# Two gated FFNs around a retention and latent-attention mixer, final norm

A Trainium2 kernel in Tile, and a series of changes to it. Each change is traced through the code, then its result is given.

The kernel runs one transformer layer on 1024 rows: a gated FFN, a mixer that joins retention and low-rank attention, a second gated FFN and a final norm. The FFN matrix products use seven block products instead of eight, and each fp32 operand is split into a high and a low part so that three `F32R` matmuls on TensorE make one product. `gate_up` walks the list `steps` under `tc.manual_schedule()` while DMAs on `nc.sync` fetch weights and store hidden sums to `hid` and weight sums to `wdt` in DRAM. `down` reads these back through `rawd` and `wd`, and it spreads the remaining entries of `rest` over its own steps. Tracked dependencies and slot releases order the engines, and pools opened on the left and the right share SBUF as two stacks.

## The inputs

The reference program's inputs, by name, type and shape:

~~~text
x: float32 [1, 1024, 1024]
positions: int32 [1, 1024]
ffn1_norm: float32 [1, 1024]
ffn1_w_gate: float32 [1, 1024, 2816]
ffn1_w_up: float32 [1, 1024, 2816]
ffn1_w_down: float32 [1, 2816, 1024]
mix_norm: float32 [1, 1024]
w_in: float32 [1, 1024, 2464]
q_norm: float32 [1, 256]
w_uq: float32 [1, 256, 768]
kv_norm: float32 [1, 128]
w_ukv: float32 [1, 128, 1024]
ret_decay_fwd: float32 [1, 8]
ret_decay_bwd: float32 [1, 8]
w_o: float32 [1, 1024, 1024]
ffn2_norm: float32 [1, 1024]
ffn2_w_gate: float32 [1, 1024, 2816]
ffn2_w_up: float32 [1, 1024, 2816]
ffn2_w_down: float32 [1, 2816, 1024]
final_norm: float32 [1024]
~~~

## The kernel

This version passes the check below. Parts that the changes do not touch are left out, as marked.

~~~python
import math
from contextlib import ExitStack
import numpy as np
import concourse.bass as bass
import concourse.tile as tile
from concourse import mybir
from concourse.bass_utils import run_bass_kernel_spmd
from concourse.masks import make_identity
from concourse._compat import with_exitstack
F32 = mybir.dt.float32
F32R = mybir.dt.float32r
BF16 = mybir.dt.bfloat16
I32 = mybir.dt.int32
AF = mybir.ActivationFunctionType
ALU = mybir.AluOpType
AX = mybir.AxisListType
PSUM = bass.MemoryType.PSUM
P = 128
S = 1024
NT = S // P
D = 1024
ND = D // P
DFF = 2816
NF = DFF // P
HA, HR, HD = 8, 8, 64
QL, KVL, RD = 256, 128, 32
QH = HD + RD
NC0 = QL + KVL + RD
C = 256
NCK = S // C
EPS = 1e-6
SCALE = QH ** -0.5
THETA = 10000.0
NROPE = 32
def _pieces(x, n, bits=8):
    out = []
    for _ in range(n - 1):
        m, e = math.frexp(x)
        c = math.ldexp(math.floor(m * 2 ** bits), e - bits)
        out.append(c)
        x -= c
    out.append(float(np.float32(x)))
    return out
def gap(pool, kb):
    pool.tile([P, kb * 256], F32, name="gap")
def fill_up(pool, size):
    pool.tile([P, size // 4], F32, name="fill", bufs=1)
class Layer:
    def __init__(self, ctx, tc):
        self.tc, self.nc, self.ctx, self.tctx = tc, tc.nc, ctx, ExitStack()
    def split(self, src, hi, lo, eng=None, scale=1.0):
        nc = self.nc
        eng = eng or nc.vector
        if scale == 1.0:
            nc.scalar.copy(out=hi, in_=src)
        else:
            nc.scalar.activation(out=hi, in_=src, func=AF.Copy, scale=scale)
        if scale == 1.0:
            eng.tensor_tensor(out=lo, in0=src, in1=hi.bitcast(F32), op=ALU.subtract)
        else:
            nc.vector.scalar_tensor_tensor(out=lo, in0=src, scalar=scale, in1=hi.bitcast(F32),
                                     op0=ALU.mult, op1=ALU.subtract)
    def rsqrt(self, pool, ss, mult, k, tag, later=False):
        v = self.nc.vector
        a = pool.tile([P, 4, k], F32, name=tag)
        x, y, t, w = (a[:, i] for i in range(4))
        ops = [
            lambda: v.tensor_scalar(out=x, in0=ss, scalar1=mult, scalar2=EPS,
                                    op0=ALU.mult, op1=ALU.add),
            lambda: v.tensor_scalar(out=t.bitcast(I32), in0=x.bitcast(I32), scalar1=1,
                                    scalar2=None, op0=ALU.logical_shift_right),
            lambda: v.tensor_scalar(out=y.bitcast(I32), in0=t.bitcast(I32), scalar1=-1.0,
                                    scalar2=float(0x5F3759DF), op0=ALU.mult, op1=ALU.add),
            lambda: v.tensor_scalar(out=w, in0=x, scalar1=-0.5, scalar2=None, op0=ALU.mult)]
        for _ in range(3):
            if k == 1:
                ops.append(lambda: v.scalar_tensor_tensor(out=t, in0=y, scalar=y, in1=w,
                                                          op0=ALU.mult, op1=ALU.mult))
            else:
                ops.append(lambda: v.tensor_tensor(out=t, in0=y, in1=y, op=ALU.mult))
                ops.append(lambda: v.tensor_tensor(out=t, in0=t, in1=w, op=ALU.mult))
            ops.append(lambda: v.scalar_tensor_tensor(out=y, in0=t, scalar=1.5, in1=y,
                                                      op0=ALU.add, op1=ALU.mult))
        if later:
            return y, ops
        for f in ops:
            f()
        return y
    def mm3(self, out, l, r, start, stop):
        mm = self.nc.tensor.matmul
        mm(out, l[0], r[0], start=start, stop=False)
        mm(out, l[0], r[1], start=False, stop=False)
        mm(out, l[1], r[0], start=False, stop=stop)
    def row_squares(self, pool, t, junk):
        nc = self.nc
        s2 = pool.tile([P, 2], F32, name="s2")
# ... lines 97 to 100 left out
        ss = pool.tile([P, 1], F32, name="ss")
        nc.vector.tensor_tensor(out=ss, in0=s2[:, 0:1], in1=s2[:, 1:2], op=ALU.add)
        return ss
    def norm_parts(self, gbc, alloc, x, early):
        nc, v = self.nc, self.nc.vector
        xns, rs, chains = {}, {}, {}
        def some(k):
            for c in sorted(chains):
                for f in chains[c][:k]:
                    f()
                del chains[c][:k]
        def stats(c, later=False):
            if early:
                junk = [self.ps.tile([P, S], F32, name="mm") for _ in range(2)]
# ... lines 115 to 117 left out
            ss = self.small.tile([P, 2], F32, name="ss2", bufs=4)
            for i in range(2):
                nc.scalar.activation(out=junk[i], in_=self.h[:, 2 * c + i, :], func=AF.Square,
                                     accum_out=ss[:, i:i + 1])
            rs[c], chains[c] = self.rsqrt(self.small, ss, 1.0 / D, 2, "rs2", later=True)
            if not later:
                some(99)
        def scale(c, half):
            for f in chains.pop(c, ()):
                f()
            if c not in xns:
                xns[c] = alloc()
            xn, hs = xns[c], slice(half * 512, (half + 1) * 512)
            for i in range(2):
                h, r = self.h[:, 2 * c + i, hs], rs[c][:, i:i + 1]
                if half:
                    nc.gpsimd.tensor_tensor(out=xn[:, i, hs], in0=h, in1=gbc[:, hs], op=ALU.mult)
                    v.tensor_scalar(out=xn[:, i, hs], in0=xn[:, i, hs], scalar1=r, scalar2=None,
                                    op0=ALU.mult)
                else:
                    v.scalar_tensor_tensor(out=xn[:, i, hs], in0=h, scalar=r, in1=gbc[:, hs],
                                           op0=ALU.mult, op1=ALU.mult)
                some(1)
        def turn(c, q):
            ps = self.ps.tile([P, 2, 2, P], F32, name="tp")
            for j in range(2):
                dt = 2 * q + j
                for i in range(2):
                    nc.tensor.transpose(ps[:, j, i], xns[c][:, i, dt * P:(dt + 1) * P],
                                        self.ident)
            dst = x[q][:, :, :, 2 * c * P:2 * (c + 1) * P]
            self.split(ps.rearrange("p j i n -> p j (i n)"), dst[:, :, 0], dst[:, :, 1])
            some(3)
        return stats, scale, turn
    def gain_rows(self, pool, gain):
        gbc = pool.tile([P, D], F32, name="gbc", bufs=1)
        self.nc.sync.dma_start(out=gbc, in_=gain.partition_broadcast(P))
        return gbc
    def x_tiles(self, pool):
        return [pool.tile([P, 2, 2, S], F32R, name=f"x{i}") for i in range(ND // 2)]
    @staticmethod
    def x_part(x, dt, cs):
        t = x[dt // 2]
        return t[:, dt % 2, 0, cs], t[:, dt % 2, 1, cs]
    def start(self, x):
        nc, tc = self.nc, self.tc
        keep = self.ctx.enter_context(tc.tile_pool(name="keep", bufs=1))
        fill_up(keep, 480)
        self.small = self.ctx.enter_context(tc.tile_pool(name="small", bufs=2))
        self.ps = self.ctx.enter_context(tc.tile_pool(name="ps", bufs=2, space=PSUM))
        fill_up(self.ctx.enter_context(tc.tile_pool(name="edge", bufs=1, side="right")), 480)
        self.h = self.ctx.enter_context(tc.tile_pool(name="h", bufs=1)).tile([P, NT, D], F32,
                                                                             name="h")
        self.xv = x[0].rearrange("(t p) d -> t p d", p=P)
        dram = self.ctx.enter_context(tc.tile_pool(name="dram", bufs=1,
                                                   space=bass.MemoryType.DRAM))
        self.hid = dram.tile([NF // 2, 7, P, 512], F32, name="hid")
        self.wdt = dram.tile([NF // 2, 4, P, 512], F32, name="wdt")
        self.hres = dram.tile([NT, P, D], F32, name="hres")
        self.load_x(0, 1)
        warm = self.small.tile([P, 1], F32, name="warm", bufs=1)
        nc.vector.memset(warm, 0.0)
        nc.scalar.activation(out=warm, in_=warm, func=AF.Silu)
        self.ident = keep.tile([P, P], F32, name="ident")
        make_identity(nc, self.ident)
    def load_x(self, a, b):
        for t in range(a, b):
            self.nc.sync.dma_start(out=self.h[:, t, :], in_=self.xv[t])
    def ffn(self, gain, wg, wu, wd, first, extra=None):
# ... lines 187 to 189 left out
        if first:
            self.tabs = self.tctx.enter_context(tc.tile_pool(name="tabs", bufs=1))
# ... lines 192 to 194 left out
    def gate_up(self, ctx, gain, wg, wu, wd, first):
        nc, tc, v = self.nc, self.tc, self.nc.vector
        HF = S // 2
        EARLY = 4
        def open_pool(name, bufs=1, side="left"):
            return ctx.enter_context(tc.tile_pool(name=name, bufs=bufs, side=side,
                                                  reuse_waits="tile"))
        epool = open_pool("early")
        early = epool.tile([P, 8, 512], F32, name="early")
# ... lines 204 to 207 left out
        def fetch(n, f):
            raw = raws[n, f] = rpool.tile([P, D], F32, name="raw")
            w = {"g": wg, "u": wu}[n][0]
            nc.sync.dma_start(out=raw.rearrange("p (t n) -> p t n", n=P),
                              in_=w[:, f * P:(f + 1) * P].rearrange("(t p) n -> p t n", p=P))
        h1, h2 = slice(0, 512), slice(512, 1024)
        def combine(f, eng=nc.gpsimd):
            g, u = raws["g", f], raws["u", f]
            s = sums[f] = {k: spool.tile([P, 512], F32, name="s") for k in (1, 3, 2, 4)}
            tt = eng.tensor_tensor
            tt(out=s[1], in0=u[:, h1], in1=u[:, h2], op=ALU.add)
            tt(out=s[2], in0=s[1], in1=g[:, h1], op=ALU.subtract)
            tt(out=s[3], in0=g[:, h1], in1=u[:, h1], op=ALU.subtract)
        def combine4(f, eng=nc.gpsimd):
            s = sums[f]
            eng.tensor_tensor(out=s[4], in0=raws["g", f][:, h2], in1=s[2], op=ALU.subtract)
        def convert(f, k):
            src = (raws["g", f][:, h1] if k == "a11" else raws["g", f][:, h2] if k == "a12" else
                   raws["u", f][:, h2] if k == "a22" else sums[f][k])
            w = wpool.tile([P, 2, 512], F32R, name="gu")
            self.split(src, w[:, 0], w[:, 1])
            wts[f, k] = w
# ... lines 230 to 241 left out
        def take(name):
            i = turns[name] = turns.get(name, -1) + 1
            row, cols = room[name][i % len(room[name])]
            return self.h[:, row, cols]
        banks, kept = {}, {}
        def p1(f):
            banks[f] = [self.ps.tile([P, HF], F32, name="dn")]
            product(banks[f][0], f, "a11", "11", True)
            kept[f, "p1"] = (early[:, 2 * f] if f < EARLY else
                             take("p1"))
            nc.scalar.copy(out=kept[f, "p1"], in_=banks[f][0])
        def p2(f):
            product(banks[f][0], f, "a12", "21", False)
            kept[f, "gate1"] = (early[:, 2 * f + 1] if f < EARLY else
                                take("gate1"))
            nc.scalar.activation(out=kept[f, "gate1"], in_=banks[f][0], func=AF.Silu)
        def add(out, ps, other):
            v.tensor_tensor(out=out, in0=ps, in1=other, op=ALU.add)
        def p6(f):
            b = self.ps.tile([P, HF], F32, name="tp")
            product(b, f, 2, "t2", True)
            kept[f, "u2"] = take("u2")
            add(kept[f, "u2"], b, kept[f, "p1"])
        def p7(f):
            mm = self.ps.tile([P, S], F32, name="mm")
            banks[f] += [mm[:, h1], mm[:, h2]]
            product(banks[f][1], f, 3, "t3", True)
            kept[f, "u3"] = take("u3")
            add(kept[f, "u3"], banks[f][1], kept[f, "u2"])
        def p5(f):
            product(banks[f][2], f, 1, "t1", True)
            kept[f, "up"] = take("up")
            add(kept[f, "up"][:, h2], banks[f][2], kept[f, "u3"])
        def p4(f):
            product(banks[f][1], f, "a22", "t4", False)
            up = kept[f, "up"]
            add(up[:, h1], banks[f][1], kept[f, "u2"])
            v.tensor_tensor(out=up[:, h1], in0=up[:, h1], in1=kept[f, "gate1"], op=ALU.mult)
        def p3(f):
# ... lines 281 to 285 left out
            return [lambda: v.tensor_tensor(out=up[:, h2], in0=up[:, h2], in1=g, op=ALU.mult)]
        def store(f):
            up, m = kept[f, "hidden"], f // 2
            nc.sync.dma_start(out=self.hid[m, f % 2], in_=up[:, h1])
            if f % 2:
                nc.sync.dma_start(out=self.hid[m, 2], in_=up[:, h2])
        def hidden_sums(m):
            e, o = kept.pop((2 * m, "hidden")), kept[2 * m + 1, "hidden"]
            s1, s2 = take("s"), take("s")
            tt = nc.gpsimd.tensor_tensor
            tt(out=s1, in0=e[:, h2], in1=o[:, h2], op=ALU.add)
            tt(out=s2, in0=s1, in1=e[:, h1], op=ALU.subtract)
            tt(out=e[:, h2], in0=e[:, h1], in1=e[:, h2], op=ALU.subtract)
            tt(out=e[:, h1], in0=o[:, h1], in1=s2, op=ALU.subtract)
            return [lambda i=i, s=s: nc.sync.dma_start(out=self.hid[m, i], in_=s)
                    for i, s in ((3, s1), (4, s2), (5, e[:, h2]), (6, e[:, h1]))]
        def fetch_down(m):
            b = kept["down", m] = early[:, 4 * (m % 2):4 * (m % 2) + 4]
            for i in range(2):
                nc.sync.dma_start(out=b[:, 2 * i:2 * i + 2].rearrange("p k n -> p (k n)"),
                                  in_=wd[0][(2 * m + i) * P:(2 * m + i + 1) * P])
        def down_sums(m):
            b = kept.pop(("down", m))
            tt = nc.gpsimd.tensor_tensor
            tt(out=b[:, 0], in0=b[:, 1], in1=b[:, 0], op=ALU.subtract)
            tt(out=b[:, 1], in0=b[:, 3], in1=b[:, 1], op=ALU.subtract)
            tt(out=b[:, 3], in0=b[:, 3], in1=b[:, 0], op=ALU.subtract)
            tt(out=b[:, 2], in0=b[:, 2], in1=b[:, 3], op=ALU.subtract)
            return [lambda i=i, j=j: nc.sync.dma_start(out=self.wdt[m, i], in_=b[:, j])
                    for i, j in ((0, 0), (1, 3), (2, 1), (3, 2))]
        pools = {}
        def x_block(k):
            pools[k] = tc.tile_pool(name=f"x{k}", bufs=1, reuse_waits="tile")
            pool = pools[k].__enter__()
            ctx.push(pools[k])
            X[k] = pool.tile([P, 2, 4, HF], F32R, name=f"x{k}")
        for k in ("11", "21", "t2", "t3", "t1", "t4"):
            x_block(k)
        with tc.tile_pool(name="gbc", bufs=2, reuse_waits="tile") as gpool:
# ... lines 325 to 337 left out
            def stats(t0, n):
                ss = gpool.tile([P, n], F32, name=f"ssn{n}", bufs=2)
                for i in range(n):
                    junk = self.ps.tile([P, S], F32, name="mm")
# ... lines 342 to 344 left out
                for i in range(n):
                    rs[t0 + i] = r[:, i:i + 1]
            def scale(t):
                h, r = self.h[:, t], rs[t]
                v.scalar_tensor_tensor(out=h, in0=h, scalar=r, in1=gbc, op0=ALU.mult, op1=ALU.mult)
            def turn(k, t, src):
                ps = self.ps.tile([P, 4, P], F32, name="tp")
                for j in range(4):
                    nc.tensor.transpose(ps[:, j], src[:, j * P:(j + 1) * P], self.ident)
                dst = X[k][:, :, :, t * P:(t + 1) * P]
                self.split(ps, dst[:, 0], dst[:, 1])
            def minus(o, a, b):
                v.tensor_tensor(out=o, in0=a, in1=b, op=ALU.subtract)
# ... lines 358 to 378 left out
            for t in range(4):
                scale(t + 4)
                minus(lo[:, t, h1], hi[:, t, h1], lo[:, t, h1])
                t2s[t] = gpool.tile([P, 512], F32, name="t2", bufs=4)
# ... lines 383 to 429 left out
        steps += [(p7, EARLY), (p3, EARLY - 1)]
        for f in range(EARLY, NF):
            steps += [(p7, f)] * (f > EARLY) + [(p2, f), (p5, f)] + [(p1, f + 1)] * (f + 1 < NF)
            steps += [(p4, f)] + [(p6, f + 1)] * (f + 1 < NF) + [(p3, f)]
        when = list(range(5, NF, 2))
        with tc.manual_schedule():
            late, due = [], {}
            def at(n, *what):
                due.setdefault(n, []).extend(what)
            def operand(n):
                if n < len(steps):
                    convert(steps[n][1], names[steps[n][0]])
            for n in (0, 1):
                operand(n)
            for n, (g, f) in enumerate(steps):
# ... lines 445 to 447 left out
                late = g(f) or []
                if g is p7 and f + 1 < NF:
                    if f >= EARLY:
                        fetch("u", f + 1)
                    combine(f + 1)
                for c in due.pop(n, ()):
                    c()
                if g is p3:
                    at(n + 1, lambda f=f: store(f))
                    if f % 2 and f + 1 < NF:
                        at(n + 1, lambda n=n, f=f: at(n + 4, *hidden_sums(f // 2)))
                elif g is p5:
                    if f in when:
                        at(n + 2, *down_sums(when.index(f)))
                        if f + 1 == NF:
                            at(n + 1, lambda: fetch_down(len(when)))
                            at(n + 2, lambda: fetch_down(len(when) + 1))
                    if f + 1 < NF:
                        combine4(f + 1)
                    if f + 1 < EARLY:
                        fetch("g", f + 2)
                        fetch("u", f + 2)
                elif g is p4:
                    if f + 1 >= EARLY and f + 2 < NF:
                        fetch("g", f + 2)
                    if f + 1 in when:
                        at(n + 1, lambda f=f: fetch_down(when.index(f + 1)))
        for c in late:
            c()
        stores = hidden_sums(NF // 2 - 1)
        for m in (len(when), len(when) + 1):
            stores += down_sums(m)
        return [lambda: store(NF - 1)] + stores
    def down(self, ctx, wd, first, extra, rest):
        nc, tc = self.nc, self.tc
        v = nc.vector
        tail = not first
        upool = ctx.enter_context(tc.tile_pool(name="u", bufs=1))
        rpool = ctx.enter_context(tc.tile_pool(name="rawd", bufs=3, reuse_waits="tile"))
        wpool = ctx.enter_context(tc.tile_pool(name="wd", bufs=3, reuse_waits="tile"))
        HF, NM = 512, NF // 2
        if tail:
            lpool = ctx.enter_context(tc.tile_pool(name="wl", bufs=NM, reuse_waits="tile"))
        if extra:
            tab = ctx.enter_context(tc.tile_pool(name="tab", bufs=1)).tile([P, 2 * D], F32,
                                                                          name="tab")
        res = self.xv if first else self.hres
        u1, u2, u3 = (upool.tile([P, 4, HF], F32, name=f"u{i}") for i in range(3))
        def quadrant(i, j, t):
            return self.h[:, 4 * i + t, j * HF:(j + 1) * HF]
        def load(m, a, b):
            raw = rpool.tile([P, 2, HF], F32, name="rawd")
            nc.sync.dma_start(out=raw[:, 0], in_=self.hid[m, a])
            if isinstance(b, int):
                src = self.wdt[m, b - 1]
            else:
                r, c = 2 * m + b[0], b[1] * HF
                src = wd[0][r * P:(r + 1) * P, c:c + HF]
            nc.sync.dma_start(out=raw[:, 1], in_=src)
            return raw
        def operands(raw, last):
            w = (lpool if last else wpool).tile([P, 2, 2, HF], F32R, name="wl" if last else "wd")
            self.split(raw.rearrange("p k n -> p (k n)"), w[:, 0].rearrange("p k n -> p (k n)"),
                       w[:, 1].rearrange("p k n -> p (k n)"))
            return w
        def mm(out, w, t, start, stop):
            ts_ = slice(t * P, (t + 1) * P)
            for i, (p, q) in enumerate(((0, 0), (0, 1), (1, 0))):
                nc.tensor.matmul(out, w[:, p, 0, ts_], w[:, q, 1], start=start and i == 0,
                                 stop=stop and i == 2, skip_group_check=True)
        def half_add(out, ps, other):
            v.scalar_tensor_tensor(out=out, in0=ps, scalar=0.5, in1=other, op0=ALU.mult,
                                   op1=ALU.add)
        def add(i, j, t, u):
            q = quadrant(i, j, t)
            nc.gpsimd.tensor_tensor(out=q, in0=q, in1=u[:, t], op=ALU.add)
        def to_quadrant(i, j):
            return lambda t, ps: half_add(quadrant(i, j, t), ps, quadrant(i, j, t))
        def after1(t, ps):
            nc.scalar.activation(out=u1[:, t], in_=ps, func=AF.Copy, scale=0.5)
        def after6(t, ps):
            half_add(u2[:, t], ps, u1[:, t])
            add(0, 1, t, u2)
            add(1, 0, t, u2)
        def after7(t, ps):
            half_add(u3[:, t], ps, u2[:, t])
            add(1, 1, t, u3)
# ... lines 535 to 546 left out
        def fetch(upto):
            while todo_load and len(todo_split) - len(todo_load) < upto:
                n, m = todo_load.pop(0)
                loads[n, m] = load(m, *passes[n][2:4])
        def prepare(n, m):
            while (n, m) not in ready:
                fetch(2)
                k = todo_split.pop(0)
                ready[k] = operands(loads.pop(k), tail and k[0] == last)
        seq = [(n, m) for n in range(last + 1 - tail) for m in range(NM)]
        with tc.manual_schedule():
            fetch(3)
            for i, (n, m) in enumerate(seq):
                side, on, a, b, after = passes[n]
                if m == 0 and not on and side == 0:
                    banks[0] = [self.ps.tile([P, HF], F32, name=("dn", "tp")[t % 2])
                                for t in range(4)]
                elif m == 0 and not on:
                    ms = [self.ps.tile([P, S], F32, name="mm") for _ in range(2)]
# ... lines 566 to 575 left out
                if n == 1 and m < NT:
                    nc.sync.dma_start(out=self.h[:, m], in_=res[m])
                if m == NM - 1:
                    for t in range(4):
                        after(t, banks[side][t])
            if tail:
                prepare(last, NM - 1)
                side, after = passes[last][0], passes[last][4]
                for t in range(4):
                    for m in range(NM):
                        mm(banks[side][t], ready[last, m], t, False, m == NM - 1)
                    after(t, banks[side][t])
        if extra:
            extra(tab)
    def tables(self, buf, positions, dec_f, dec_b):
        nc, v = self.nc, self.nc.vector
        n, H2, at = NROPE, 2 * HR, 0
        def scratch(*shape):
            nonlocal at
            size = math.prod(shape)
            t = buf[:, at:at + size]
            at += size
            return t if len(shape) == 1 else t.rearrange("p (a b) -> p a b", a=shape[0])
        d, a, z, z2 = (scratch(H2) for _ in range(4))
        nc.sync.dma_start(out=d[:, 0:HR], in_=dec_f[0].partition_broadcast(P))
# ... lines 601 to 612 left out
        lg = self.lg = self.tabs.tile([P, H2], F32, name="lg")
        v.scalar_tensor_tensor(out=lg, in0=a, scalar=-2.0, in1=d, op0=ALU.mult, op1=ALU.add)
        pairs = lg.rearrange("p (s g a) -> p s g a", s=2, a=2)
        self.cdec = self.tabs.tile([P, 2, HR // 2], F32, name="cdec")
# ... lines 617 to 621 left out
        lgr = self.lgr = self.tabs.tile([P, HR], F32, name="lgr")
# ... lines 623 to 627 left out
        tab = self.kdec = self.tabs.tile([P, 2, H2], F32, name="kdec")
# ... lines 629 to 647 left out
        self.cos = self.tabs.tile([P, NT, n], F32, name="cos")
        self.sin = self.tabs.tile([P, NT, n], F32, name="sin")
# ... lines 650 to 667 left out
    def masks(self):
        nc, v, lg = self.nc, self.nc.vector, self.lg
        W = C + P
# ... lines 671 to 684 left out
    def rope(self, pool, src, dst, cos, sin, nh, half):
        nc, v = self.nc, self.nc.vector
        a = pool.tile([P, nh, 2, half], F32, name="ropeA")
        b = pool.tile([P, nh, 2, half], F32, name="ropeB")
        s4 = src.rearrange("p h (two f) -> p h two f", two=2)
        d4 = dst.rearrange("p h (two f) -> p h two f", two=2)
        for t, table in ((a, cos), (b, sin)):
            tb = table.unsqueeze(1).unsqueeze(1).broadcast_to([P, nh, 2, half])
            v.tensor_tensor(out=t, in0=s4, in1=tb, op=ALU.mult)
        nc.gpsimd.tensor_tensor(out=d4[:, :, 0], in0=a[:, :, 0], in1=b[:, :, 1], op=ALU.subtract)
        nc.gpsimd.tensor_tensor(out=d4[:, :, 1], in0=a[:, :, 1], in1=b[:, :, 0], op=ALU.add)
    def mix(self, mix_norm, w_in, q_norm, w_uq, kv_norm, w_ukv, w_o):
        nc, tc = self.nc, self.tc
        rctx, kctx, xctx, cctx, mctx = (ExitStack() for _ in range(5))
        def open_pool(name, bufs=1, side="right"):
            return tc.tile_pool(name=name, bufs=bufs, side=side)
        with open_pool("edge2") as edge, open_pool("rg") as rg_pool:
            fill_up(edge, 32)
            self.rg = rg_pool.tile([P, NT, HR * HD], F32, name="rg")
            c_pool = cctx.enter_context(open_pool("c", side="left"))
            self.c = c_pool.tile([P, NT, NC0], F32, name="c")
            ret = self.project(mix_norm, w_in, q_norm, kv_norm, rctx, kctx, xctx)
            with open_pool("ret", 2) as pool:
                with tc.manual_schedule():
                    mla = self.mla_prepare(ret.send(pool), w_uq, w_ukv)
                    next(mla)
                    next(ret)
                kctx.close()
                mla.send([mctx.enter_context(open_pool(nm, 2, "left")) for nm in ("mlaq", "mlap")])
                for _ in ret:
                    pass
            xctx.close()
            with open_pool("qn") as qn_pool, open_pool("rawo", 4) as raws:
                self.qn = qn_pool.tile([P, NT, HA, QH], F32, name="qn")
                with open_pool("mla") as keep:
                    project_out = self.out_project(raws, keep, rg_pool, w_o)
                    with open_pool("vhl") as vpool:
                        try:
# ... lines 723 to 725 left out
                        for ctx in (mctx, rctx, cctx, self.tctx):
                            ctx.close()
                        next(project_out)
                        with open_pool("atts", 2) as small, open_pool("att", 2) as pool:
                            self.attention(small, pool, project_out)
                    for _ in project_out:
                        pass
    def project(self, mix_norm, w_in, q_norm, kv_norm, rctx, kctx, xctx):
        nc, tc = self.nc, self.tc
        w = w_in[0].rearrange("(t p) n -> p t n", p=P)
        CW = 256
        wctx = ExitStack()
        xpool = xctx.enter_context(tc.tile_pool(name="x", bufs=1, side="right"))
        x = self.x_tiles(xpool)
        with (tc.tile_pool(name="gap", bufs=1) as pg, tc.tile_pool(name="w0", bufs=2) as p0,
              tc.tile_pool(name="xn", bufs=2, side="right") as pn):
            gap(pg, 23)
            w0 = p0.tile([P, 2, ND, NC0], F32R, name="w0", bufs=1)
            for dt in range(0, ND, 2):
                raw = p0.tile([P, 2, NC0], F32, name="raw0")
                nc.sync.dma_start(out=raw, in_=w[:, dt:dt + 2, 0:NC0])
                self.split(raw, w0[:, 0, dt:dt + 2], w0[:, 1, dt:dt + 2])
            gbc = self.gain_rows(p0, mix_norm[0])
            stats, scale, turn = self.norm_parts(
                gbc, lambda: pn.tile([P, 2, D], F32, name="xn"), x, False)
            order = (2, 3, 0, 1)
            def products(t):
                ts_ = slice(t * P, (t + 1) * P)
                o = self.ps.tile([P, 512], F32, name="dn")
# ... lines 755 to 769 left out
        wpool = wctx.enter_context(tc.tile_pool(name="win", bufs=2, side="right"))
        tiles = {}
        def load(ch, dt):
            raw = wpool.tile([P, 2, CW], F32, name="rawin")
            c0 = NC0 + ch * CW
            nc.sync.dma_start(out=raw, in_=w[:, dt:dt + 2, c0:c0 + CW])
            wts = []
            for i in range(2):
                wts.append(wpool.tile([P, 2, CW], F32R, name="win", bufs=5))
                self.split(raw[:, i], wts[i][:, 0], wts[i][:, 1])
            return wts
        nh = CW // HD
        for ch in range(8):
            if ch % 2 == 0:
                ms = [self.ps.tile([P, S], F32, name="mm") for _ in range(2)]
                os_ = [ms[t // 4][:, (t % 4) * CW:(t % 4 + 1) * CW] for t in range(NT)]
            else:
                ms = [self.ps.tile([P, 512], F32, name=("dn", "tp")[i % 2]) for i in range(4)]
# ... lines 788 to 803 left out
            if ch == 0:
                self.rq, self.rk, self.mask, self.rv = (
                    ctx.enter_context(tc.tile_pool(name=nm, bufs=1)).tile([P, HR, k], F32, name=nm)
# ... lines 807 to 813 left out
            for t in range(NT):
# ... lines 815 to 819 left out
                elif kind == 2:
                    vv = self.rv[:, t, cs].rearrange("p (h d) -> p h d", h=nh)
                    nc.scalar.copy(out=self.rv[:, t, cs], in_=os_[t])
                    mu = self.small.tile([P, nh], F32, name="mu")
# ... lines 824 to 832 left out
    def retention(self, xpool):
# ... lines 834 to 837 left out
        def carve(name, dtype, *names):
            buf = xpool.tile([P, 4 * S], dtype, name=name, bufs=1)
            at = 0
            for nm in names:
                nm, size = nm if isinstance(nm, tuple) else (nm, S)
                places.setdefault(nm, []).append(buf[:, at:at + size])
                at += size
        def take(nm, *shape):
            i = turns[nm] = turns.get(nm, -1) + 1
            t = places[nm][i % len(places[nm])]
            names = " ".join("abc"[:len(shape)])
            return t.rearrange(f"p ({names}) -> p {names}", **dict(zip("abc", shape)))
        def queries(half):
            qz.append([take("qz", 2, 512) for _ in range(2)])
            for a in range(2):
                nc.gpsimd.memset(qz[half][a][(1 - a) * HD:(2 - a) * HD].bitcast(F32), 0.0)
        def transposes(src, hp, half, ps=None):
            cs = slice(hp * P, (hp + 1) * P)
            if ps is None:
                ps = self.ps.tile([P, 512], F32, name="tp")
# ... lines 858 to 872 left out
        queues = {"act": [], "dve": [], "pool": []}
        def fill(eng, k=1):
            q = queues[eng]
            for _, f in q[:k]:
                f()
            del q[:k]
        def need(eng, key):
            q = queues[eng]
            last = max((i for i, (x, _) in enumerate(q) if x == key), default=-1)
            fill(eng, last + 1)
        def whole(h):
            return h % 2 == 1
        def value_parts(h):
# ... lines 886 to 888 left out
            vs[h] = vhl, qdec
            def hi():
                nc.scalar.copy(out=vhl[:, :, 0], in_=self.rv[:, :, hc])
                queues["pool"].append((("v", h), lambda: nc.gpsimd.tensor_tensor(
                    out=vhl[:, :, 1], in0=self.rv[:, :, hc], in1=vhl[:, :, 0].bitcast(F32),
                    op=ALU.subtract)))
# ... lines 895 to 906 left out
        def states(hp, ps=None):
            if ps is None:
                ps = self.ps.tile([P, 512], F32, name="tp")
# ... lines 910 to 939 left out
        def scores(h, half, c):
            k, q = kTs[h // 2, half], qz[half][h % 2]
            if c == 0:
                ps = self.ps.tile([P, S], F32, name="mm")
# ... lines 944 to 950 left out
        def masked(h, half, c):
# ... lines 952 to 954 left out
            sf = take("sw", R2, C) if whole(h) else pool.tile([P, R2, C], F32, name="sf", bufs=2)
# ... lines 956 to 963 left out
        def cross(h, half):
            q = qz[half][h % 2]
            u = us[h, half] = self.ps.tile([P, 512], F32, name="dn")
# ... lines 967 to 973 left out
        def decay(h, half):
            need("act", ("qdec", h))
            u3 = us[h, half].rearrange("p (c i) -> p c i", c=2)
            v.tensor_tensor(out=u3, in0=u3, in1=vs[h][1].unsqueeze(1).broadcast_to([P, 2, C]),
                            op=ALU.mult)
# ... lines 979 to 995 left out
        def output(h, half):
            ot = units[h, half] = pool.tile([P, 512], F32, name="ot")
            nc.scalar.copy(out=ot, in_=us.pop((h, half)))
        def place(src, hp, half):
            return src[:, half * 4:half * 4 + 4, hp * P:(hp + 1) * P]
        def back(h, half):
            ot = units.pop((h, half))
            ps = self.ps.tile([P, 512], F32, name="tp")
            for j in range(4):
                nc.tensor.transpose(ps[:, j * P:(j + 1) * P], ot[:, j * P:(j + 1) * P], self.ident)
            def reduce():
                v.tensor_reduce(out=self.rq[:, half * 4:half * 4 + 4, h * HD:(h + 1) * HD],
                                in_=ps.rearrange("p (j s e) -> p j e s", j=4, s=2), axis=AX.X,
                                op=ALU.add)
            return reduce
        def square(hp, half):
            sq = sums[hp, half] = pool.tile([P, 4, P], F32, name="sq", bufs=1)
            queues["act"].append((("sq", hp, half), lambda: nc.scalar.activation(
                out=sq, in_=place(self.rq, hp, half), func=AF.Square)))
        def total(hp, half):
            need("act", ("sq", hp, half))
            if half == 0:
                sums[hp] = self.small.tile([P, 2, 4, 2], F32, name="ss16")
# ... lines 1019 to 1040 left out
        def unit(i):
            return seq[i] if 0 <= i < n else None
# ... lines 1043 to 1047 left out
        ps = self.ps.tile([P, S], F32, name="mm")
# ... lines 1049 to 1055 left out
        states(0, self.ps.tile([P, S], F32, name="mm")[:, 0:512])()
# ... lines 1057 to 1059 left out
        places["shl"].append(pool.tile([P, S], F32R, name="shl", bufs=1))
        places["qdec"].append(pool.tile([P, C], F32, name="qdec", bufs=1))
        qdist = pool.tile([P, C], F32, name="qdist", bufs=1)
# ... lines 1063 to 1069 left out
        for i in range(-1, n + 7):
            now, past, old = unit(i), unit(i - 1), unit(i - 2)
            if i == n - 2:
                yield xpool.tile([P, 4 * S], F32, name="x0", bufs=1)
# ... lines 1074 to 1123 left out
    def low_rank_norms(self, pool, q_norm, kv_norm):
# ... lines 1125 to 1129 left out
        s2 = self.small.tile([P, 2, NT], F32, name="ss16")
        for t in range(NT):
            sq = pool.tile([P, QL], F32, name="ropeA")
# ... lines 1133 to 1146 left out
    def mla_prepare(self, raw, w_uq, w_ukv):
        nc, v, c = self.nc, self.nc.vector, self.c
        NQ = HA * QH
# ... lines 1150 to 1154 left out
        def heads(t):
            return t.rearrange("p (h d) -> p h d", h=HA)
        def transposes(col, tiles, rows=P):
            ps = self.ps.tile([P, 512], F32, name="tp")
            for j, (t, k) in enumerate(tiles):
                nc.tensor.transpose(ps[0:rows, j * P:(j + 1) * P],
                                    c[:, t, col + k * P:col + k * P + rows], self.ident)
            return ps
        cqTs = {}
        def cq(u):
            ps = transposes(0, [(2 * u + i, j) for i in range(2) for j in range(2)])
            cqTs[u] = qpool.tile([P, 2, 2, 2, P], F32R, name="cqT")
            dst = cqTs[u].rearrange("p s i j n -> p s (i j n)")
            self.split(ps, dst[:, 0], dst[:, 1])
        wv = pool.tile([P, 2, HA * HD], F32R, name="wv", bufs=1)
        wq = qpool.tile([P, 2, 2, NQ], F32R, name="wq", bufs=1)
        again = pool.tile([P, S], F32, name="rawm", bufs=1)
# ... lines 1172 to 1179 left out
        self.ckvT = keep.tile([P, 2, S], F32R, name="ckvT")
        self.wk = keep.tile([P, 2, HA * HD], F32R, name="wk")
        self.kT = [keep.tile([P, 2, S], F32R, name=f"kT{i}") for i in range(2)]
        self.vhl = vpool.tile([P, NT, HA, 2, HD], F32R, name="vhl")
        def ckv(half):
            ps = transposes(QL, [(half * 4 + j, 0) for j in range(4)])
            hs = slice(half * 512, (half + 1) * 512)
            self.split(ps, self.ckvT[:, 0, hs], self.ckvT[:, 1, hs])
        def kpe(half):
            ps = transposes(NC0 - QH, [(half * 4 + j, 0) for j in range(4)], QH)
            hs, pe = slice(half * 512, (half + 1) * 512), slice(HD, QH)
            for kt in self.kT:
                self.split(ps[pe], kt[pe, 0, hs], kt[pe, 1, hs], scale=-SCALE)
        def queries(t):
            cqT = cqTs[t // 2]
            q_ps = self.ps.tile([P, S], F32, name="mm")[:, 32:32 + NQ]
# ... lines 1196 to 1204 left out
        def values(t):
            ts_ = slice(t * P, (t + 1) * P)
            v_ps = self.ps.tile([P, 512], F32, name="dn")
            self.mm3(v_ps, (self.ckvT[:, 0, ts_], self.ckvT[:, 1, ts_]),
                     (wv[:, 0], wv[:, 1]), True, True)
            self.split(heads(v_ps), self.vhl[:, t, :, 0], self.vhl[:, t, :, 1])
# ... lines 1211 to 1225 left out
    def attention(self, small, pool, after):
# ... lines 1227 to 1229 left out
        def keys2(hp):
            tmp = second.pop(hp)
            for half in range(2):
                hs = slice(half * 512, (half + 1) * 512)
                self.split(tmp[0:HD, hs], self.kT[1][0:HD, 0, hs], self.kT[1][0:HD, 1, hs],
                           eng=nc.gpsimd)
        def keys(hp):
            tmp = pool.tile([P, S], F32, name="k2", bufs=1)
            second[hp] = tmp
            for half in range(2):
                hs = slice(half * 512, (half + 1) * 512)
                ps = self.ps.tile([P, 512], F32, name="dn")
# ... lines 1242 to 1247 left out
        def queries(h, halves=(0, 1)):
            if halves[0] == 0:
                qTs[h] = pool.tile([P, 2, S], F32R, name="qTa")
            qT = qTs[h]
            for half in halves:
                ps = self.ps.tile([P, 512], F32, name="tp")
# ... lines 1254 to 1259 left out
        def scores(h, t):
            kT, qT = self.kT[h % 2], qTs[h]
            ts_ = slice(t * P, (t + 1) * P)
            ps = self.ps.tile([P, S], F32, name="mm")
# ... lines 1264 to 1267 left out
            mx = small.tile([P, 1], F32, name="mx", bufs=4)
            v.tensor_reduce(out=mx, in_=ps, axis=AX.X, op=ALU.min)
            pr = pool.tile([P, S], F32, name="pr")
            if t % 2 == 0:
                sums[h, t // 2] = small.tile([P, 2], F32, name="sum", bufs=6)
# ... lines 1273 to 1275 left out
        def flip(h, t):
            pr = pts.pop((h, t))
            if t % 2 == 0:
                pts[h, "T", t // 2] = pool.tile([P, 2, NT, 2 * P], F32R, name="pT")
            pT = pts[h, "T", t // 2]
            for half in range(2):
                ps = self.ps.tile([P, 512], F32, name="tp")
# ... lines 1283 to 1289 left out
        def values(h, u):
            pT = pts.pop((h, "T", u))
            ps = self.ps.tile([P, 512], F32, name="dn")
# ... lines 1293 to 1298 left out
            ot = small.tile([P, 2 * P], F32, name="ota")
            nc.scalar.copy(out=ot, in_=o)
            pts[h, "O", u] = ot
        def finish(h, u):
            ot = pts.pop((h, "O", u))
            ps = self.ps.tile([P, 512], F32, name="dn")
            for j in range(2):
                nc.tensor.transpose(ps[:, j * P:(j + 1) * P], ot[:, j * P:(j + 1) * P], self.ident)
            on = small.tile([P, 2, HD], F32, name="ona")
            v.tensor_reduce(out=on, in_=ps[:, 0:2 * P].rearrange("p (j s e) -> p j e s", j=2, s=2),
                            axis=AX.X, op=ALU.add)
            ri = small.tile([P, 2], F32, name="ri", bufs=6)
            v.reciprocal(out=ri, in_=sums.pop((h, u)))
            nc.gpsimd.tensor_tensor(out=mixed[:, 2 * u:2 * u + 2, h // 2, h % 2 * HD:(h % 2 + 1) * HD], in0=on,
                                    in1=ri.unsqueeze(2).broadcast_to([P, 2, HD]), op=ALU.mult)
        seq = [(h, t) for h in range(HA) for t in range(NT)]
        for i in range(len(seq) + 6):
            if i < len(seq):
                h, t = seq[i]
                if t == 0 and h == 0:
# ... lines 1319 to 1336 left out
    def out_project(self, raws, keep, rg_pool, w_o):
        nc, tc, v = self.nc, self.tc, self.nc.vector
        w = w_o[0].rearrange("(t p) n -> p t n", p=P)
        CW = 256
        NCH = D // CW
        mixed = self.qn.rearrange("p t (g a) d -> p t g (a d)", a=2)
        def fetch(ch):
            out = []
            for dt in range(0, ND, 2):
                out.append(raws.tile([P, 2, CW], F32, name="rawo"))
                nc.sync.dma_start(out=out[-1], in_=w[:, dt:dt + 2, ch * CW:(ch + 1) * CW])
            return out
        def weights(ch):
            if ch % 2:
                t = rg_pool.tile([P, 2, ND, CW], F32R, name="rg")
                return t[:, 0], t[:, 1]
            return [keep.tile([P, ND, CW], F32R, name=nm) for nm in ("ckvT", "kT0")]
        def fill(wt, dt):
            self.split(raw[dt // 2], wt[0][:, dt:dt + 2], wt[1][:, dt:dt + 2])
# ... lines 1356 to 1361 left out
        ms = [keep.tile([P, 2, ND, P], F32R, name="kT1")]
        def transposes(t):
            for half in (1, 0):
                ps = self.ps.tile([P, 512], F32, name="tp")
# ... lines 1366 to 1373 left out
        with ExitStack() as ctx:
            ms += [ctx.enter_context(tc.tile_pool(name=f"m{t}", bufs=1)).tile(
                [P, 2, ND, P], F32R, name=f"m{t}") for t in range(1, NT)]
            transposes(1)
            for ch in range(NCH):
                if ch + 1 < NCH:
                    raw = fetch(ch + 1)
                for t in range(NT):
                    o = self.ps.tile([P, 512], F32, name="dn")
# ... lines 1383 to 1394 left out
    def final(self, gain, out):
        nc, tc = self.nc, self.tc
        ov = out[0].rearrange("(t p) d -> t p d", p=P)
        with tc.tile_pool(name="fin", bufs=4, side="right") as pool:
            gbc = self.gain_rows(pool, gain)
            for t in (4, 5, 6, 7, 0, 1, 2, 3):
                xn = pool.tile([P, D], F32, name="fo")
# ... lines 1402 to 1417 left out
@with_exitstack
def kernel_body(ctx, tc, x, positions, ffn1_norm, ffn1_w_gate, ffn1_w_up, ffn1_w_down,
                      mix_norm, w_in, q_norm, w_uq, kv_norm, w_ukv, ret_decay_fwd, ret_decay_bwd,
                      w_o, ffn2_norm, ffn2_w_gate, ffn2_w_up, ffn2_w_down, final_norm, out):
# ... lines 1422 to 1428 left out
_INS = ["x", "positions", "ffn1_norm", "ffn1_w_gate", "ffn1_w_up", "ffn1_w_down", "mix_norm",
        "w_in", "q_norm", "w_uq", "kv_norm", "w_ukv", "ret_decay_fwd", "ret_decay_bwd", "w_o",
        "ffn2_norm", "ffn2_w_gate", "ffn2_w_up", "ffn2_w_down", "final_norm"]
def kernel(**inputs):
# ... lines 1433 to 1435 left out
    for name in _INS:
        a = np.ascontiguousarray(inputs[name])
        arrays[f"in_{name}"] = a
        args.append(nc.dram_tensor(f"in_{name}", a.shape, mybir.dt.from_np(a.dtype),
                                   kind="ExternalInput").ap())
    args.append(nc.dram_tensor("out_0", (1, S, D), F32, kind="ExternalOutput").ap())
# ... lines 1442 to 1446 left out
~~~

## The check

Each version is built for the chip and then run in the instruction-level simulator with its race detector on. The run must end, and the outputs must be finite and agree with the reference within bounds. A version can fail by a data race (a PSUM bank conflict among them), a semaphore race, a deadlock, NaN or inf, wrong values, a read of memory that it has not written, or a refusal by the build. The simulator fills memory that was never written with NaN and refuses most reads of bytes that still belong to an earlier tile. Tile gives a tile its slot at its first write; tiles of one tag take their slots in the order in which the code first writes them, while other ready work may be reordered; a deadlock over slots is found when the kernel is built.

## Change 1, to the kernel above

This one passes the check and is taken as given; a later change starts from it.

~~~diff
--- before.py
+++ after.py
@@ -130,13 +130,8 @@
             xn, hs = xns[c], slice(half * 512, (half + 1) * 512)
             for i in range(2):
                 h, r = self.h[:, 2 * c + i, hs], rs[c][:, i:i + 1]
-                if half:
-                    nc.gpsimd.tensor_tensor(out=xn[:, i, hs], in0=h, in1=gbc[:, hs], op=ALU.mult)
-                    v.tensor_scalar(out=xn[:, i, hs], in0=xn[:, i, hs], scalar1=r, scalar2=None,
-                                    op0=ALU.mult)
-                else:
-                    v.scalar_tensor_tensor(out=xn[:, i, hs], in0=h, scalar=r, in1=gbc[:, hs],
-                                           op0=ALU.mult, op1=ALU.mult)
+                v.scalar_tensor_tensor(out=xn[:, i, hs], in0=h, scalar=r, in1=gbc[:, hs],
+                                       op0=ALU.mult, op1=ALU.mult)
                 some(1)
         def turn(c, q):
             ps = self.ps.tile([P, 2, 2, P], F32, name="tp")
@@ -300,7 +295,8 @@
             return [lambda i=i, s=s: nc.sync.dma_start(out=self.hid[m, i], in_=s)
                     for i, s in ((3, s1), (4, s2), (5, e[:, h2]), (6, e[:, h1]))]
         def fetch_down(m):
-            b = kept["down", m] = early[:, 4 * (m % 2):4 * (m % 2) + 4]
+            b = kept["down", m] = (early[:, 4 * (m % 2):4 * (m % 2) + 4] if m < len(when) else
+                                   self.h[:, 2:4].rearrange("p r (k n) -> p (r k) n", k=2))
             for i in range(2):
                 nc.sync.dma_start(out=b[:, 2 * i:2 * i + 2].rearrange("p k n -> p (k n)"),
                                   in_=wd[0][(2 * m + i) * P:(2 * m + i + 1) * P])
@@ -431,7 +427,7 @@
         for f in range(EARLY, NF):
             steps += [(p7, f)] * (f > EARLY) + [(p2, f), (p5, f)] + [(p1, f + 1)] * (f + 1 < NF)
             steps += [(p4, f)] + [(p6, f + 1)] * (f + 1 < NF) + [(p3, f)]
-        when = list(range(5, NF, 2))
+        when = list(range(5, NF - 2, 2)) + [NF - 2, NF - 1]
         with tc.manual_schedule():
             late, due = [], {}
             def at(n, *what):
@@ -459,9 +455,6 @@
                 elif g is p5:
                     if f in when:
                         at(n + 2, *down_sums(when.index(f)))
-                        if f + 1 == NF:
-                            at(n + 1, lambda: fetch_down(len(when)))
-                            at(n + 2, lambda: fetch_down(len(when) + 1))
                     if f + 1 < NF:
                         combine4(f + 1)
                     if f + 1 < EARLY:
@@ -474,25 +467,28 @@
                         at(n + 1, lambda f=f: fetch_down(when.index(f + 1)))
         for c in late:
             c()
-        stores = hidden_sums(NF // 2 - 1)
-        for m in (len(when), len(when) + 1):
-            stores += down_sums(m)
-        return [lambda: store(NF - 1)] + stores
+        rest = [lambda: store(NF - 1)] + hidden_sums(NF // 2 - 1)
+        later = []
+        rest += [lambda: fetch_down(NF // 2 - 1), lambda: None, lambda: None,
+                 lambda: later.extend(down_sums(NF // 2 - 1))]
+        rest += [lambda: None] * 4 + [lambda: later.pop(0)()] * 4
+        return rest
     def down(self, ctx, wd, first, extra, rest):
         nc, tc = self.nc, self.tc
         v = nc.vector
         tail = not first
-        upool = ctx.enter_context(tc.tile_pool(name="u", bufs=1))
-        rpool = ctx.enter_context(tc.tile_pool(name="rawd", bufs=3, reuse_waits="tile"))
-        wpool = ctx.enter_context(tc.tile_pool(name="wd", bufs=3, reuse_waits="tile"))
         HF, NM = 512, NF // 2
+        def open_pool(name, bufs):
+            return ctx.enter_context(tc.tile_pool(name=name, bufs=bufs, reuse_waits="tile"))
+        u1, u2 = (open_pool(nm, 1).tile([P, 4, HF], F32, name=nm) for nm in ("u1", "u2"))
+        rpool, wpool = open_pool("rawd", 3), open_pool("wd", 3)
         if tail:
-            lpool = ctx.enter_context(tc.tile_pool(name="wl", bufs=NM, reuse_waits="tile"))
+            lpool = open_pool("wl", NM)
+        u3 = open_pool("u3", 1).tile([P, 4, HF], F32, name="u3")
         if extra:
-            tab = ctx.enter_context(tc.tile_pool(name="tab", bufs=1)).tile([P, 2 * D], F32,
-                                                                          name="tab")
+            tab = open_pool("tab", 1).tile([P, 2 * D], F32, name="tab")
         res = self.xv if first else self.hres
-        u1, u2, u3 = (upool.tile([P, 4, HF], F32, name=f"u{i}") for i in range(3))
+        marks = []
         def quadrant(i, j, t):
             return self.h[:, 4 * i + t, j * HF:(j + 1) * HF]
         def load(m, a, b):
@@ -507,8 +503,9 @@
             return raw
         def operands(raw, last):
             w = (lpool if last else wpool).tile([P, 2, 2, HF], F32R, name="wl" if last else "wd")
-            self.split(raw.rearrange("p k n -> p (k n)"), w[:, 0].rearrange("p k n -> p (k n)"),
-                       w[:, 1].rearrange("p k n -> p (k n)"))
+            marks.append(self.split(raw.rearrange("p k n -> p (k n)"),
+                                    w[:, 0].rearrange("p k n -> p (k n)"),
+                                    w[:, 1].rearrange("p k n -> p (k n)")))
             return w
         def mm(out, w, t, start, stop):
             ts_ = slice(t * P, (t + 1) * P)
@@ -730,6 +727,7 @@
                             self.attention(small, pool, project_out)
                     for _ in project_out:
                         pass
+        self.tctx.close()
     def project(self, mix_norm, w_in, q_norm, kv_norm, rctx, kctx, xctx):
         nc, tc = self.nc, self.tc
         w = w_in[0].rearrange("(t p) n -> p t n", p=P)
@@ -1304,7 +1302,7 @@
             ps = self.ps.tile([P, 512], F32, name="dn")
             for j in range(2):
                 nc.tensor.transpose(ps[:, j * P:(j + 1) * P], ot[:, j * P:(j + 1) * P], self.ident)
-            on = small.tile([P, 2, HD], F32, name="ona")
+            on = small.tile([P, 2, HD], F32, name="ona", bufs=1)
             v.tensor_reduce(out=on, in_=ps[:, 0:2 * P].rearrange("p (j s e) -> p j e s", j=2, s=2),
                             axis=AX.X, op=ALU.add)
             ri = small.tile([P, 2], F32, name="ri", bufs=6)
~~~

## Change 2, on top of change 1

This one passes the check and is taken as given; later changes start from it.

~~~diff
--- before.py
+++ after.py
@@ -52,14 +52,16 @@
         nc = self.nc
         eng = eng or nc.vector
         if scale == 1.0:
-            nc.scalar.copy(out=hi, in_=src)
+            a = nc.scalar.copy(out=hi, in_=src)
         else:
-            nc.scalar.activation(out=hi, in_=src, func=AF.Copy, scale=scale)
+            a = nc.scalar.activation(out=hi, in_=src, func=AF.Copy, scale=scale)
         if scale == 1.0:
-            eng.tensor_tensor(out=lo, in0=src, in1=hi.bitcast(F32), op=ALU.subtract)
+            b = eng.tensor_tensor(out=lo, in0=src, in1=hi.bitcast(F32), op=ALU.subtract)
         else:
-            nc.vector.scalar_tensor_tensor(out=lo, in0=src, scalar=scale, in1=hi.bitcast(F32),
-                                     op0=ALU.mult, op1=ALU.subtract)
+            b = nc.vector.scalar_tensor_tensor(out=lo, in0=src, scalar=scale,
+                                               in1=hi.bitcast(F32), op0=ALU.mult,
+                                               op1=ALU.subtract)
+        return a, b
     def rsqrt(self, pool, ss, mult, k, tag, later=False):
         v = self.nc.vector
         a = pool.tile([P, 4, k], F32, name=tag)
@@ -453,7 +455,9 @@
                     if f % 2 and f + 1 < NF:
                         at(n + 1, lambda n=n, f=f: at(n + 4, *hidden_sums(f // 2)))
                 elif g is p5:
-                    if f in when:
+                    if f == NF - 1:
+                        stores = down_sums(when.index(f))
+                    elif f in when:
                         at(n + 2, *down_sums(when.index(f)))
                     if f + 1 < NF:
                         combine4(f + 1)
@@ -467,11 +471,11 @@
                         at(n + 1, lambda f=f: fetch_down(when.index(f + 1)))
         for c in late:
             c()
-        rest = [lambda: store(NF - 1)] + hidden_sums(NF // 2 - 1)
+        rest = [lambda: store(NF - 1)] + stores + hidden_sums(NF // 2 - 1)
         later = []
         rest += [lambda: fetch_down(NF // 2 - 1), lambda: None, lambda: None,
                  lambda: later.extend(down_sums(NF // 2 - 1))]
-        rest += [lambda: None] * 4 + [lambda: later.pop(0)()] * 4
+        rest += [lambda: None] * 3 + [lambda: later.pop(0)()] * 4
         return rest
     def down(self, ctx, wd, first, extra, rest):
         nc, tc = self.nc, self.tc
@@ -583,7 +587,8 @@
                         mm(banks[side][t], ready[last, m], t, False, m == NM - 1)
                     after(t, banks[side][t])
         if extra:
-            extra(tab)
+            with tc.issue_after(marks[NM][0].ins), tc.issue_after(marks[NM][1].ins):
+                extra(tab)
     def tables(self, buf, positions, dec_f, dec_b):
         nc, v = self.nc, self.nc.vector
         n, H2, at = NROPE, 2 * HR, 0
@@ -695,7 +700,7 @@
         rctx, kctx, xctx, cctx, mctx = (ExitStack() for _ in range(5))
         def open_pool(name, bufs=1, side="right"):
             return tc.tile_pool(name=name, bufs=bufs, side=side)
-        with open_pool("edge2") as edge, open_pool("rg") as rg_pool:
+        with open_pool("edge2") as edge, open_pool("rg", side="left") as rg_pool:
             fill_up(edge, 32)
             self.rg = rg_pool.tile([P, NT, HR * HD], F32, name="rg")
             c_pool = cctx.enter_context(open_pool("c", side="left"))
@@ -720,7 +725,7 @@
                             mla.send((keep, vpool))
                         except StopIteration:
                             pass
-                        for ctx in (mctx, rctx, cctx, self.tctx):
+                        for ctx in (mctx, rctx, cctx):
                             ctx.close()
                         next(project_out)
                         with open_pool("atts", 2) as small, open_pool("att", 2) as pool:
~~~

## Change 3, on top of change 2

~~~diff
--- before.py
+++ after.py
@@ -455,9 +455,7 @@
                     if f % 2 and f + 1 < NF:
                         at(n + 1, lambda n=n, f=f: at(n + 4, *hidden_sums(f // 2)))
                 elif g is p5:
-                    if f == NF - 1:
-                        stores = down_sums(when.index(f))
-                    elif f in when:
+                    if f in when:
                         at(n + 2, *down_sums(when.index(f)))
                     if f + 1 < NF:
                         combine4(f + 1)
@@ -471,11 +469,11 @@
                         at(n + 1, lambda f=f: fetch_down(when.index(f + 1)))
         for c in late:
             c()
-        rest = [lambda: store(NF - 1)] + stores + hidden_sums(NF // 2 - 1)
+        rest = [lambda: store(NF - 1)] + hidden_sums(NF // 2 - 1)
         later = []
         rest += [lambda: fetch_down(NF // 2 - 1), lambda: None, lambda: None,
                  lambda: later.extend(down_sums(NF // 2 - 1))]
-        rest += [lambda: None] * 3 + [lambda: later.pop(0)()] * 4
+        rest += [lambda: None] * 4 + [lambda: later.pop(0)()] * 4
         return rest
     def down(self, ctx, wd, first, extra, rest):
         nc, tc = self.nc, self.tc
~~~

The change schedules the last in-loop `down_sums` stores two steps after `p5` again instead of passing them to `rest`, and adds one empty slot to `rest`. Two things are to be checked: whether step `n + 2` after `p5(NF - 1)` exists so that its `wdt` stores are issued, and whether the `later` stores read `self.h[:, 2:4]` before `down` reloads those rows.

With `NF` = 22 the last trip that builds `steps` appends `p7`, `p2`, `p5`, `p4` and `p3` for f = 21, because the `f + 1 < NF` terms drop out. If `p5` is step n, `p3` is step n + 2, the final index. `when` has ten entries and `when.index(21)` is 9. The four lambdas of `down_sums(9)` enter `due` at step n, and the trip of `p3` takes them with `due.pop(n, ())`. All of `wdt[9]` is therefore issued inside `gate_up`, and no entry of `rest` reads `early`.

`rest` has 17 entries: `store(NF - 1)` at 0, hidden stores at 1 to 4, `fetch_down` at 5, `down_sums` at 8, the `later` stores at 13 to 16. The version it starts from has 20, with those stores at 16 to 19; since it passes, they must come ahead of the reload `out=self.h[:, m], in_=res[m]`. Taken in list order, each moves three places earlier, so rows 2 and 3 are read first. `fetch_down` still follows entries 0 to 4, which store the hidden blocks.

Verdict: it passes the check.

Result: the version passed the check.

## Change 4, on top of change 2

~~~diff
--- before.py
+++ after.py
@@ -297,8 +297,7 @@
             return [lambda i=i, s=s: nc.sync.dma_start(out=self.hid[m, i], in_=s)
                     for i, s in ((3, s1), (4, s2), (5, e[:, h2]), (6, e[:, h1]))]
         def fetch_down(m):
-            b = kept["down", m] = (early[:, 4 * (m % 2):4 * (m % 2) + 4] if m < len(when) else
-                                   self.h[:, 2:4].rearrange("p r (k n) -> p (r k) n", k=2))
+            b = kept["down", m] = early[:, 4 * (m % 2):4 * (m % 2) + 4]
             for i in range(2):
                 nc.sync.dma_start(out=b[:, 2 * i:2 * i + 2].rearrange("p k n -> p (k n)"),
                                   in_=wd[0][(2 * m + i) * P:(2 * m + i + 1) * P])
@@ -429,7 +428,7 @@
         for f in range(EARLY, NF):
             steps += [(p7, f)] * (f > EARLY) + [(p2, f), (p5, f)] + [(p1, f + 1)] * (f + 1 < NF)
             steps += [(p4, f)] + [(p6, f + 1)] * (f + 1 < NF) + [(p3, f)]
-        when = list(range(5, NF - 2, 2)) + [NF - 2, NF - 1]
+        when = list(range(5, NF, 2))
         with tc.manual_schedule():
             late, due = [], {}
             def at(n, *what):
@@ -455,10 +454,10 @@
                     if f % 2 and f + 1 < NF:
                         at(n + 1, lambda n=n, f=f: at(n + 4, *hidden_sums(f // 2)))
                 elif g is p5:
-                    if f == NF - 1:
-                        stores = down_sums(when.index(f))
-                    elif f in when:
+                    if f in when:
                         at(n + 2, *down_sums(when.index(f)))
+                    if f + 2 == NF:
+                        at(n + 1, lambda: fetch_down(len(when)))
                     if f + 1 < NF:
                         combine4(f + 1)
                     if f + 1 < EARLY:
@@ -471,27 +470,28 @@
                         at(n + 1, lambda f=f: fetch_down(when.index(f + 1)))
         for c in late:
             c()
-        rest = [lambda: store(NF - 1)] + stores + hidden_sums(NF // 2 - 1)
+        rest = [lambda: store(NF - 1)] + hidden_sums(NF // 2 - 1)
+        m = len(when)
+        rest += down_sums(m) + [lambda: fetch_down(m + 1)]
         later = []
-        rest += [lambda: fetch_down(NF // 2 - 1), lambda: None, lambda: None,
-                 lambda: later.extend(down_sums(NF // 2 - 1))]
-        rest += [lambda: None] * 3 + [lambda: later.pop(0)()] * 4
+        rest += [lambda: later.extend(down_sums(m + 1))] + [lambda: None] * 4
+        rest += [lambda: later.pop(0)()] * 4
         return rest
     def down(self, ctx, wd, first, extra, rest):
         nc, tc = self.nc, self.tc
         v = nc.vector
         tail = not first
+        rpool = ctx.enter_context(tc.tile_pool(name="rawd", bufs=3, reuse_waits="tile"))
+        wpool = ctx.enter_context(tc.tile_pool(name="wd", bufs=3, reuse_waits="tile"))
         HF, NM = 512, NF // 2
-        def open_pool(name, bufs):
-            return ctx.enter_context(tc.tile_pool(name=name, bufs=bufs, reuse_waits="tile"))
-        u1, u2 = (open_pool(nm, 1).tile([P, 4, HF], F32, name=nm) for nm in ("u1", "u2"))
-        rpool, wpool = open_pool("rawd", 3), open_pool("wd", 3)
         if tail:
-            lpool = open_pool("wl", NM)
-        u3 = open_pool("u3", 1).tile([P, 4, HF], F32, name="u3")
+            lpool = ctx.enter_context(tc.tile_pool(name="wl", bufs=NM, reuse_waits="tile"))
+        upool = ctx.enter_context(tc.tile_pool(name="u", bufs=1))
         if extra:
-            tab = open_pool("tab", 1).tile([P, 2 * D], F32, name="tab")
+            tab = ctx.enter_context(tc.tile_pool(name="tab", bufs=1)).tile([P, 2 * D], F32,
+                                                                          name="tab")
         res = self.xv if first else self.hres
+        u1, u2, u3 = (upool.tile([P, 4, HF], F32, name=f"u{i}") for i in range(3))
         marks = []
         def quadrant(i, j, t):
             return self.h[:, 4 * i + t, j * HF:(j + 1) * HF]
@@ -587,6 +587,7 @@
                         mm(banks[side][t], ready[last, m], t, False, m == NM - 1)
                     after(t, banks[side][t])
         if extra:
+            print([x for x in dir(marks[NM][0]) if x[0]!='_'])
             with tc.issue_after(marks[NM][0].ins), tc.issue_after(marks[NM][1].ins):
                 extra(tab)
     def tables(self, buf, positions, dec_f, dec_b):
@@ -700,7 +701,7 @@
         rctx, kctx, xctx, cctx, mctx = (ExitStack() for _ in range(5))
         def open_pool(name, bufs=1, side="right"):
             return tc.tile_pool(name=name, bufs=bufs, side=side)
-        with open_pool("edge2") as edge, open_pool("rg", side="left") as rg_pool:
+        with open_pool("edge2") as edge, open_pool("rg") as rg_pool:
             fill_up(edge, 32)
             self.rg = rg_pool.tile([P, NT, HR * HD], F32, name="rg")
             c_pool = cctx.enter_context(open_pool("c", side="left"))
@@ -725,14 +726,13 @@
                             mla.send((keep, vpool))
                         except StopIteration:
                             pass
-                        for ctx in (mctx, rctx, cctx):
+                        for ctx in (mctx, rctx, cctx, self.tctx):
                             ctx.close()
                         next(project_out)
                         with open_pool("atts", 2) as small, open_pool("att", 2) as pool:
                             self.attention(small, pool, project_out)
                     for _ in project_out:
                         pass
-        self.tctx.close()
     def project(self, mix_norm, w_in, q_norm, kv_norm, rctx, kctx, xctx):
         nc, tc = self.nc, self.tc
         w = w_in[0].rearrange("(t p) n -> p t n", p=P)
@@ -1307,7 +1307,7 @@
             ps = self.ps.tile([P, 512], F32, name="dn")
             for j in range(2):
                 nc.tensor.transpose(ps[:, j * P:(j + 1) * P], ot[:, j * P:(j + 1) * P], self.ident)
-            on = small.tile([P, 2, HD], F32, name="ona", bufs=1)
+            on = small.tile([P, 2, HD], F32, name="ona")
             v.tensor_reduce(out=on, in_=ps[:, 0:2 * P].rearrange("p (j s e) -> p j e s", j=2, s=2),
                             axis=AX.X, op=ALU.add)
             ri = small.tile([P, 2], F32, name="ri", bufs=6)
~~~

The change returns the last down blocks to `early`, fetches the final one inside `rest`, opens `rawd` and `wd` before `u`, and restores earlier pool placement. Two things are to be checked: whether `early` still owns its bytes when `rest` runs `fetch_down(m + 1)` and `down_sums(m + 1)`, and whether `wdt[m + 1]` is stored before any `load` reads it.

`early` is the first pool `gate_up` opens on the left: 8 × 512 × 4 bytes, 16 KiB per partition. `down` now opens `rawd` first on that side, three slots of 2 × 512 × 4 bytes, so its slots lie on bytes of `early`. `rest` carries the four stores of `down_sums(9)`, then `fetch_down(10)`, `down_sums(10)` and its four stores, all on `early`. Its release needs every one of these accesses, up to the last `later.pop(0)()`.

Under `tc.manual_schedule()` the order is fixed, and `fetch(3)` stands before the step loop over which `rest`, with its `[lambda: None] * 4` spacing, is spread. The first `load` writes `rawd` and finds none of its three slots free; it waits for `early` to be released. That release waits for the entries of `rest`, and they stand behind this `load`. The circle is closed and no slot can ever come free.

A `load` of `wdt[10]` comes later still, so its order against the stores is never reached.

Verdict: it deadlocks.

Result: the version deadlocked.

~~~text
DeadlockException: Deadlock detected!
  line 1445, in kernel: with tile.TileContext(nc) as tc:
~~~

## Change 5, on top of change 2

~~~diff
--- before.py
+++ after.py
@@ -455,9 +455,7 @@
                     if f % 2 and f + 1 < NF:
                         at(n + 1, lambda n=n, f=f: at(n + 4, *hidden_sums(f // 2)))
                 elif g is p5:
-                    if f == NF - 1:
-                        stores = down_sums(when.index(f))
-                    elif f in when:
+                    if f in when:
                         at(n + 2, *down_sums(when.index(f)))
                     if f + 1 < NF:
                         combine4(f + 1)
@@ -471,11 +469,11 @@
                         at(n + 1, lambda f=f: fetch_down(when.index(f + 1)))
         for c in late:
             c()
-        rest = [lambda: store(NF - 1)] + stores + hidden_sums(NF // 2 - 1)
+        rest = [lambda: store(NF - 1)] + hidden_sums(NF // 2 - 1)
         later = []
         rest += [lambda: fetch_down(NF // 2 - 1), lambda: None, lambda: None,
                  lambda: later.extend(down_sums(NF // 2 - 1))]
-        rest += [lambda: None] * 3 + [lambda: later.pop(0)()] * 4
+        rest += [lambda: None] * 4 + [lambda: later.pop(0)()] * 4
         return rest
     def down(self, ctx, wd, first, extra, rest):
         nc, tc = self.nc, self.tc
@@ -700,7 +698,7 @@
         rctx, kctx, xctx, cctx, mctx = (ExitStack() for _ in range(5))
         def open_pool(name, bufs=1, side="right"):
             return tc.tile_pool(name=name, bufs=bufs, side=side)
-        with open_pool("edge2") as edge, open_pool("rg", side="left") as rg_pool:
+        with open_pool("edge2") as edge, open_pool("rg") as rg_pool:
             fill_up(edge, 32)
             self.rg = rg_pool.tile([P, NT, HR * HD], F32, name="rg")
             c_pool = cctx.enter_context(open_pool("c", side="left"))
@@ -725,7 +723,7 @@
                             mla.send((keep, vpool))
                         except StopIteration:
                             pass
-                        for ctx in (mctx, rctx, cctx):
+                        for ctx in (mctx, rctx, cctx, self.tctx):
                             ctx.close()
                         next(project_out)
                         with open_pool("atts", 2) as small, open_pool("att", 2) as pool:
~~~

The change puts the last in-loop `down_sums` stores back at step `n + 2`, moves `rg` to the right side and closes `tctx` before `attention`. Two things are to be checked: whether the `wdt` stores queued at `p5(NF - 1)` fall on a step that runs, and whether `tabs` is on top of the left stack and no longer read when `tctx` closes.

For f = 21 `steps` ends with `p5`, `p4`, `p3`, so n + 2 after `p5(21)` is the last index. `when.index(21)` is 9, and the trip of `p3` issues the four `wdt[9]` stores through `due.pop(n, ())`. `rest` shrinks from 20 entries to 17, and its `later` stores move from places 16 to 19 up to 13 to 16, still behind `fetch_down` at 5 and `down_sums` at 8.

`tabs` entered the left stack through `self.tctx` in the first `ffn`; `c` and the pools of `rctx` and `mctx` came above it. The loop closes `mctx`, `rctx`, `cctx`, then `self.tctx`, and `rg` now lies on the right, so `tabs` is on top at its turn. By then `for _ in ret` has drained retention and `mla.send((keep, vpool))` has run on to `StopIteration`. The kernel above closes `self.tctx` at this line before `attention`, and that body reads no table.

`rg` only changes sides, so the room between the stacks during `attention` grows by the size of `tabs`. The later `self.tctx.close()` finds an empty stack.

Verdict: it passes the check.

Result: the version passed the check.
